# A change to a kernel

A Trainium2 kernel in Tile. Each change is traced through the code before it is run; then its result is given, and at the end why.

## The inputs

From the reference program:

~~~python
D_MODEL = 2048
BATCH = 1
SEQ = 256
DEPTH = 1
MIX_WIDTH = D_MODEL
ATTN_WIDTH = MIX_WIDTH // 2
SSM_WIDTH = MIX_WIDTH - ATTN_WIDTH
HEAD_DIM = 64
N_Q_HEADS = ATTN_WIDTH // HEAD_DIM
KV_RATIO = 8
N_KV_HEADS = N_Q_HEADS // KV_RATIO
KV_DIM = N_KV_HEADS * HEAD_DIM
WINDOW = 128
SSM_GROUP = 16
N_SSM_GROUPS = SSM_WIDTH // SSM_GROUP
STATE = 64
IN_COLS = ATTN_WIDTH + 2 * KV_DIM + SSM_WIDTH
D_FF = ((8 * D_MODEL // 3 + 255) // 256) * 256
CONV_WIDTH = 3
EPS = 1e-6
NEG = -1e30
kernel_name = "hybrid_swa_s5_convffn_sandwich_adaln"
_drawn_inputs = setup_inputs
def setup_inputs(seed: int = 0) -> dict:
    key = jax.random.key(seed)
    ks = jax.random.split(key, 32)
    nrm = jax.random.normal
    G, P, H = N_SSM_GROUPS, STATE, SSM_GROUP
    return {
        "x": nrm(ks[0], (BATCH, SEQ, D_MODEL), jnp.float32),
        "c": nrm(ks[1], (BATCH, D_MODEL), jnp.float32),
        "w_ada": nrm(ks[2], (DEPTH, D_MODEL, 6 * D_MODEL), jnp.float32) * (0.5 * D_MODEL ** -0.5),
        "b_ada": nrm(ks[3], (DEPTH, 6 * D_MODEL), jnp.float32) * 0.02,
        "g_pre_mix": 1.0 + 0.1 * nrm(ks[4], (DEPTH, D_MODEL), jnp.float32),
        "g_post_mix": 1.0 + 0.1 * nrm(ks[5], (DEPTH, D_MODEL), jnp.float32),
        "w_in": nrm(ks[6], (DEPTH, D_MODEL, IN_COLS), jnp.float32) * D_MODEL ** -0.5,
        "attn_sinks": nrm(ks[7], (DEPTH, N_Q_HEADS), jnp.float32),
        "lam_re": -0.5 + 0.01 * nrm(ks[8], (DEPTH, G, P), jnp.float32),
        "lam_im": jnp.pi * jnp.arange(P, dtype=jnp.float32)[None, None, :]
                  + 0.01 * nrm(ks[9], (DEPTH, G, P), jnp.float32),
        "log_step": jax.random.uniform(ks[10], (DEPTH, G), jnp.float32,
                                       minval=math.log(1e-3), maxval=math.log(1e-1)),
        "ssm_b_re": nrm(ks[11], (DEPTH, G, P, H), jnp.float32) * (2 * H) ** -0.5,
        "ssm_b_im": nrm(ks[12], (DEPTH, G, P, H), jnp.float32) * (2 * H) ** -0.5,
        "ssm_c_re": nrm(ks[13], (DEPTH, G, H, P), jnp.float32) * 0.5,
        "ssm_c_im": nrm(ks[14], (DEPTH, G, H, P), jnp.float32) * 0.5,
        "ssm_d": nrm(ks[15], (DEPTH, G, H), jnp.float32),
        "w_glu": nrm(ks[16], (DEPTH, SSM_WIDTH, SSM_WIDTH), jnp.float32) * SSM_WIDTH ** -0.5,
        "g_attn_out": 1.0 + 0.1 * nrm(ks[17], (DEPTH, ATTN_WIDTH), jnp.float32),
        "g_ssm_out": 1.0 + 0.1 * nrm(ks[18], (DEPTH, SSM_WIDTH), jnp.float32),
        "w_out": nrm(ks[19], (DEPTH, MIX_WIDTH, D_MODEL), jnp.float32) * MIX_WIDTH ** -0.5,
        "g_pre_ffn": 1.0 + 0.1 * nrm(ks[20], (DEPTH, D_MODEL), jnp.float32),
        "g_post_ffn": 1.0 + 0.1 * nrm(ks[21], (DEPTH, D_MODEL), jnp.float32),
        "w_up": nrm(ks[22], (DEPTH, D_MODEL, 2 * D_FF), jnp.float32) * D_MODEL ** -0.5,
        "conv_w": nrm(ks[23], (DEPTH, CONV_WIDTH, 2 * D_FF), jnp.float32) * CONV_WIDTH ** -0.5,
        "conv_b": nrm(ks[24], (DEPTH, 2 * D_FF), jnp.float32) * 0.01,
        "w_down": nrm(ks[25], (DEPTH, D_FF, D_MODEL), jnp.float32) * D_FF ** -0.5,
    }
def setup_inputs(seed=0):
    import zlib
    import numpy as np
    out = dict(_drawn_inputs(seed))
    spreads = {}
    factors = {'attn_sinks': 3.227, 'lam_re': 8.0, 'conv_b': 7.389}
    for name, (base, spread) in spreads.items():
        noise = np.random.default_rng([zlib.crc32(name.encode()), seed]).standard_normal(out[name].shape)
        drawn = base * np.exp(spread * noise) if base else spread * noise
        out[name] = __import__('jax').numpy.asarray(drawn.astype(out[name].dtype))
    for name, factor in factors.items():
        out[name] = (out[name] * factor).astype(out[name].dtype)
    return out
~~~

## The kernel

This version passes the check below. Parts that the changes do not touch are left out, as marked.

~~~python
import math
from contextlib import ExitStack
import concourse.bass as bass
import concourse.tile as tile
from concourse import mybir
from concourse._compat import with_exitstack
F32 = mybir.dt.float32
F32R = mybir.dt.float32r
AF = mybir.ActivationFunctionType
ALU = mybir.AluOpType
AX = mybir.AxisListType
PSUM = bass.MemoryType.PSUM
DRAM = bass.MemoryType.DRAM
P = 128
D = 2048
KD = D // P
S = 256
FF = 5632
KF = FF // P
HD = 64
T = 8
NC = S // T
NQ = 32
SH = 16
EPS = 1e-6
NEG = -1e30
LATE = 11
DV = (2, 3)
MAGIC = 12582912.0
TWO_PI = 2.0 * math.pi
TP1 = 6.28125
# ... lines 32 to 42 stand in the diff
               ("g_attn", 8), ("g_ssm", 8), ("sinks", 16), ("lam_re", 32), ("lam_im", 32), ("log_step", 32)):
    C1[_n] = (_off, _w)
    _off += _w
C1W = _off
C1A = C1["lam_re"][0]
def dap(ap, offset, dims):
    return bass.AP(tensor=ap.tensor, offset=ap.offset + offset, ap=[list(d) for d in dims])
@with_exitstack
def decoder_layer(ctx: ExitStack, tc: tile.TileContext, i, out):
    nc = tc.nc
    ctx.enter_context(tc.manual_schedule(engines={mybir.EngineType.SP}))
    V, A, G, PE = nc.vector, nc.scalar, nc.gpsimd, nc.tensor
# ... lines 55 to 67 left out
    const = ctx.enter_context(tc.tile_pool(name="const", bufs=1, reuse_waits="tile"))
    rawp = ctx.enter_context(tc.tile_pool(name="rawp", bufs=6, reuse_waits="tile"))
    keep = ctx.enter_context(tc.tile_pool(name="keep", bufs=1, reuse_waits="tile"))
    dram = ctx.enter_context(tc.tile_pool(name="dram", bufs=1, space=DRAM))
    psum = ctx.enter_context(tc.tile_pool(name="psum", bufs=1, space=PSUM))
    def bank(b, name):
        return psum.tile([P, 512], F32, tag=f"b{b}", name=name)
    cnt = [0]
    def raw(src, cols, name, q=None):
        cnt[0] += 1
        t = rawp.tile([P, 2048], F32, tag="raw", name=f"{name}_{cnt[0]}")
        (q or nc.sync).dma_start(t[:, :cols], src)
        return t
    c1 = const.tile([P, C1A], F32, name="c1")
    nc.sync.dma_start(c1, i["consts"][:, :C1A])
    def col(name):
        o_, w_ = C1[name]
        return c1[:, o_:o_ + w_]
    ident = col("ident")
# ... lines 87 to 92 left out
    stat = const.tile([P, 64], F32, name="stat")
    neg_half = const.tile([P, 2], F32, name="neg_half")
    V.memset(neg_half, -0.5)
    ones = const.tile([P, 32], F32, name="ones")
    V.memset(ones, 1.0)
    sel = const.tile([P, 1], F32, name="sel")
    V.reduce_sum(sel, ident[:, ::32], axis=AX.X)
    csil = const.tile([P, KD], F32, name="csil")
    A.activation(csil, col("cT"), AF.Exp, scale=-1.0)
    V.tensor_scalar_add(csil, csil, 1.0)
    V.reciprocal(csil, csil)
    V.tensor_mul(csil, csil, col("cT"))
    s0 = ExitStack()
    s0.enter_context(tc.manual_schedule(engines={mybir.EngineType.Pool}))
# ... lines 107 to 113 stand in the diff
    bp1 = const.tile([P, 6 * KD], F32, name="bp1")
# ... lines 115 to 128 stand in the diff
    def rstd_of(dst, sums, width, n):
        V.tensor_scalar(dst, sums, 1.0 / n, EPS, ALU.mult, ALU.add)
        G.tensor_tensor(dst, dst, neg_half[:, :width], ALU.pow)
    def act_scale(dst, src, s_):
        A.activation(dst, src, AF.Copy, scale=s_)
    act = ctx.enter_context(tc.tile_pool(name="act", bufs=1, reuse_waits="tile"))
    s1 = ExitStack()
    s1p = ExitStack()
    p1 = s1.enter_context(tc.tile_pool(name="p1", bufs=1, reuse_waits="tile"))
    p2b = s1.enter_context(tc.tile_pool(name="p2b", bufs=1, reuse_waits="tile"))
    p2 = s1p.enter_context(tc.tile_pool(name="p2", bufs=1, reuse_waits="tile", side="right"))
    hT = [act.tile([P, 8, S], F32, tag=f"A{j}", name=f"hT{j}") for j in range(2)]
    xsq = p1.tile([P, 2, D], F32, tag="Z0", name="xsq")
    czd = p2.tile([P, 2048], F32, tag="X", name="czd")
    rbc = czd[:, 1664:1664 + S]
    for tt in range(2):
        V.tensor_tensor_reduce(xsq[:, tt], x0[:, tt], x0[:, tt], 1.0, 0.0, ALU.mult, ALU.add, accum_out=stat[:, tt:tt + 1])
    t1 = p1.tile([P, 4096], F32, tag="Z1", name="t1")
# ... lines 147 to 160 left out
    G.tensor_tensor(edt, e_col, log_dt, ALU.pow)
    rstd_of(stat[:, 2:4], stat[:, 0:2], 2, D)
    for tt in range(2):
        for k in range(0, KD, 4):
            ps = bank(4 + (k // 4) % 2, "ps_xt")
            for kk in range(4):
                PE.transpose(ps[:, kk * P:(kk + 1) * P], x0[:, tt, (k + kk) * P:(k + kk + 1) * P], ident)
            A.copy(hT[k // 8][:, k % 8:k % 8 + 4, tt * P:(tt + 1) * P], ps.rearrange("p (a b) -> p a b", a=4))
    def norm_rows(dst, r, ps):
        for tt in range(2):
            diag = xsq[:, 0, tt * P:(tt + 1) * P]
# ... lines 172 to 183 stand in the diff
    ld_win(0)
    ld_ada(1)
    b_in = tmp1(2, NQ, SH)
    nc.sync.dma_start(b_in, i["ssm_b"])
    b_re, b_im = b_in[:, 0], b_in[:, 1]
    mag, ang, nn, rr, ab, sn, cs = (tmp1(NQ) for _ in range(7))
    dt = edt
    V.tensor_mul(mag, lr, dt)
    G.tensor_tensor(mag, e_col, mag, ALU.pow)
# ... lines 193 to 204 left out
    A.activation(cs, ab, AF.Sin, scale=-1.0, bias=half_pi)
# ... lines 206 to 225 left out
    den, t0, am1, fr, fi = (tmp1(NQ) for _ in range(5))
# ... lines 227 to 271 left out
        ps = bank(7, "ps_wt")
# ... lines 273 to 278 left out
    bd = p2b.tile([P, 2, NQ, 2 * SH], F32, tag="V", name="bd")
    G.memset(bd, 0.0)
    dd = p2.tile([P, 2, 3 * P], F32, tag="s", name="dd", bufs=2)[:, 0, :P].rearrange("p (a b) -> p a b", a=T)
    G.dma_start(dd, i["d_diag"])
    mask = p2.tile([P, 2 * P], F32, name="mask")
    G.dma_start(mask, i["mask"])
    c_in = czd[:, 0:1024].rearrange("p (a b c) -> p a b c", a=2, b=NQ)
    ztmp = czd[:, 1152:1664].rearrange("p (a b c) -> p a b c", a=QN, b=T)
    ld_win(1)
    nc.sync.dma_start(c_in, i["ssm_c"])
    Z = []
    def z_chunk(qc, e=G, ztmp=ztmp):
        if qc == 0:
            Z.extend(p1.tile([P, NQ, T, SH], F32, tag=f"Z{r}", name=f"Z{r}") for r in range(2))
        qs = slice(qc * QN, (qc + 1) * QN)
        pr, pi, pn = (pw[r][:, qs, :T] for r in range(3))
# ... lines 295 to 302 stand in the diff
    def ld_winb(k4):
        wb[k4] = raw(i["w_in_b"][k4], 2048, "winb")
    def proj_a(k, cts):
        hk = hT[k // 8][:, k % 8]
# ... lines 307 to 341 stand in the diff
        for k in range(-1, KD):
            n = k + 1
            if n == 2:
                sv = ExitStack()
                sv.enter_context(tc.manual_schedule(engines={mybir.EngineType.DVE}))
            turn = W_AT.index(k) if k in W_AT else None
            if 1 < n < KD:
# ... lines 349 to 363 stand in the diff
                    w_turn(turn, 0)
                proj_a(k, range(8, 11))
                if turn is not None:
                    w_turn(turn, 1)
                proj_a(k, range(11, 14))
            if n == 2:
                sc_re, sc_im, sc_t = a8[0][:, :, 0], a8[1][:, :, 1], a8[1][:, :, 0]
                G.tensor_copy(sc_re[:, :, 0], pw[0][:, :, T])
                G.tensor_copy(sc_im[:, :, 0], pw[1][:, :, T])
                for m in (1, 2, 4):
                    t = sc_t[:, :, :m]
                    sr = sc_re[:, :, m - 1:m].to_broadcast([P, NQ, m])
                    si = sc_im[:, :, m - 1:m].to_broadcast([P, NQ, m])
# ... lines 377 to 380 left out
                    G.tensor_sub(orr, orr, t)
                    G.tensor_mul(oi, zr, si)
                    G.tensor_mul(t, zi, sr)
                    G.tensor_add(oi, oi, t)
                G.tensor_copy(a8[0][:, :, 1], sc_re)
                G.tensor_scalar_mul(a8[1][:, :, 0], sc_im, -1.0)
            if n in W_AT:
                w_chunk(W_AT.index(n), V)
            if n == W_AT[-1] + 1:
                for g2 in range(2):
                    A.copy(bd[g2 * HD:(g2 + 1) * HD, :, :, g2 * SH:(g2 + 1) * SH], bb[g2 * HD:(g2 + 1) * HD])
                kd = p1.tile([P, P, T], F32, tag="bb", name="kd")
                ztmp2 = kd[:, :P // 2].rearrange("p (a b c) d -> p a b (c d)", a=QN, b=T)
            if n in Z_AT:
                z_chunk(Z_AT.index(n), V, ztmp2)
# ... lines 396 to 404 stand in the diff
        row = dram.tile(list(src.shape), F32, name=f"row_{cnt[0]}")
        nc.gpsimd.dma_start(row, src)
        return row
# ... lines 408 to 414 stand in the diff
    def proj_held(acc, held, tt, n):
        tk = slice(tt * P, (tt + 1) * P)
        half, n2 = n // 2, n % 2
        for _, kk, nk, hi, lo, wh, wl, of in held:
            if of == half:
                for a_, b_, last in ((hi, wh, False), (hi, wl, False), (lo, wh, True)):
                    PE.matmul(acc[tt * 4 + n], lhsT=a_[:, tk], rhs=b_[:, n2 * 512:(n2 + 1) * 512],
                              start=False, stop=(kk == nk - 1 and last))
    def proj_tokens(acc, kk, nk, hi, lo, wh, wl, half, tts=(0, 1)):
        for tt in tts:
            tk = slice(tt * P, (tt + 1) * P)
            for a_, b_, first, last in ((hi, wh, True, False), (hi, wl, False, False), (lo, wh, False, True)):
                for n2 in range(2):
                    PE.matmul(acc[tt * 4 + half * 2 + n2], lhsT=a_[:, tk], rhs=b_[:, n2 * 512:(n2 + 1) * 512],
                              start=(kk == 0 and first), stop=(kk == nk - 1 and last))
    s1m = ExitStack()
    s1m.enter_context(tc.manual_schedule(engines={mybir.EngineType.PE}))
# ... lines 432 to 446 stand in the diff
        pairs.append((ps[:, 2 * P:2 * P + 2], part, vec * KD + m))
    def cols():
        res, part, o = pairs.pop(0)
        ada_cols(part, 2, res)
        A.copy(ada[:, o:o + 2], res)
    accB = []
    def mm_winb(k4, kk):
        if k4 + kk == 0:
            accB.extend(bank(b, f"accB{b}") for b in (5, 6))
        wt = wb[k4]
        k = 4 * k4 + kk
        for ct in range(4):
            PE.matmul(accB[ct // 2][:, (ct % 2) * S:(ct % 2 + 1) * S], lhsT=wt[:, kk * 512 + ct * P:kk * 512 + (ct + 1) * P],
                      rhs=hT[k // 8][:, k % 8], start=(k == 0 and ct % 2 == 0), stop=(k == KD - 1), skip_group_check=True)
    uT = act.tile([P, 2, T, 4, NC], F32, tag="B0", name="uT")
    ud = dram.tile([2, T, SH, 8, 4 * NC], F32, name="ud")
    U = act.tile([P, 2, 8, 4, NC], F32, tag="B1", name="U")
    for b in range(4):
        m4 = 2 * b % 4
        (A.copy if b % 2 == 0 else V.tensor_copy)(
            uT[:, b // 2, ::-1, m4:m4 + 2].rearrange("p j m c -> p m j c"), accA[b].rearrange("p (m c j) -> p m j c", m=2, j=T))
# ... lines 468 to 471 left out
    kT = p2.tile([P, S], F32, name="kT")
    vT = p2.tile([P, 3 * P], F32, tag="pT", name="vT", bufs=2)[:, :S]
    A.copy(kT, accA[4][:, :S])
    A.copy(vT, accA[4][:, S:])
    qT = p2.tile([P, 8, S], F32, tag="X", name="qT")
    def q_tiles(b, e):
        e(qT[:, 2 * b:2 * b + 2].rearrange("p a b -> p (a b)"), (accA[5], accA[6], *accB)[b])
    q_tiles(0, V.tensor_copy)
# ... lines 480 to 493 stand in the diff
            for r in range(2):
                for q4 in range(4):
                    q = (half * 4 + q8) * 4 + q4
                    PE.matmul(ps[q4 * 32:(q4 + 1) * 32, q8 * P:(q8 + 1) * P], lhsT=bd[:, r, q],
                              rhs=Z[r][:, q].rearrange("p a b -> p (a b)"), start=(r == 0), stop=(r == 1),
# ... lines 499 to 511 stand in the diff
    def v_bank(vb):
        ps = bank((2, 3, 4, 7)[vb], "ps_v")
        for b4 in range(4):
            for q4 in range(4):
                q, g2 = vb * 8 + (b4 // 2) * 4 + q4, b4 % 2
                PE.matmul(ps[32 * q4:32 * q4 + 32, b4 * P:(b4 + 1) * P], lhsT=u_of(2 * q + g2),
                          rhs=W[:, q, :, g2 * HD:(g2 + 1) * HD], start=True, stop=True, tile_position=(0, 32 * q4),
                          skip_group_check=True)
        V.tensor_copy(vt(vb).rearrange("p (q r) (g s) -> p q r g s", q=2, g=2),
                      ps.rearrange("p (q g r s) -> p q r g s", q=2, g=2, r=2))
    def v_turn(vb):
        if vb == 0:
            Vs.append(p2b.tile([P, NQ, 2, NC], F32, tag="V", name="Vs"))
        ps = bank((2, 3, 4, 7)[vb], "ps_vtr")
# ... lines 526 to 532 left out
    def scan(n):
        XB = Vs[0].rearrange("p q r (b i) -> p q r b i", b=NB)
        for st in range(steps[0], steps[0] + n):
            if st < NI - 1:
                i_ = st + 1
                s1_, s2_ = st1[:, :, :, :NB], st2[:, :, :, :NB]
                V.tensor_mul(s1_, XB[:, :, :, :, i_ - 1], a8[0][:, :, :, :1].to_broadcast([P, NQ, 2, NB]))
                V.tensor_mul(s2_, XB[:, :, ::-1, :, i_ - 1], a8[1][:, :, :, :1].to_broadcast([P, NQ, 2, NB]))
                V.tensor_add(s1_, s1_, XB[:, :, :, :, i_])
                V.tensor_add(XB[:, :, :, :, i_], s1_, s2_)
            else:
                b_ = st - NI + 2
                c_ = XB[:, :, :, b_ - 1, NI - 1:NI]
                V.tensor_mul(st1, a8[0], c_.to_broadcast([P, NQ, 2, NI]))
                V.tensor_mul(st2, a8[1], c_[:, :, ::-1].to_broadcast([P, NQ, 2, NI]))
                V.tensor_add(st1, st1, st2)
                V.tensor_add(XB[:, :, :, b_], XB[:, :, :, b_], st1)
        steps[0] += n
    X2 = []
    CH = NC // 2
    def x2_half(ch):
        if ch == 0:
            X2.extend(act.tile([P, NQ // 2, 2, 2, NC], F32, tag=t, name=f"X2{t}") for t in ("A0", "B0"))
            for half in range(2):
                G.memset(X2[half], 0.0)
        c0 = max(ch * CH, 1)
        for half in range(2):
            for g2 in range(2):
                rows = slice(g2 * HD, (g2 + 1) * HD)
                (V.tensor_copy if ch and g2 else A.copy)(
                    X2[half][rows, :, :, g2, c0:(ch + 1) * CH],
                    Vs[0][rows, half * 16:half * 16 + 16, :, c0 - 1:(ch + 1) * CH - 1])
    M = []
    def toeplitz():
# ... lines 567 to 573 stand in the diff
        pss[hp] = [bank(((0, 1), (5, 6))[hp > 3 and hp % 2][h2], "ps_s") for h2 in range(2)]
        for qs, ks, os_ in ((slice(0, P), slice(0, P), slice(0, P)), (slice(P, S), slice(0, S), slice(P, 3 * P))):
            for h2 in range(2):
                rows = slice(h2 * HD, (h2 + 1) * HD)
                PE.matmul(pss[hp][h2][:, os_], lhsT=qT[rows, hp, qs], rhs=kT[rows, ks], start=True, stop=True,
                          tile_position=(h2 * HD, 0), skip_group_check=True)
    def att_max(hp):
        if hp > 1 and hp % 3 == 2:
            s_ = prob[hp] = p1.tile([P, 2, 3 * P], F32, tag="bb", name="s_")
        else:
            s_ = prob[hp] = p2.tile([P, 2, 3 * P], F32, tag="s", name="s_", bufs=2)
        st = ast[:, hp]
        for h2 in range(2):
            sink = col("sinks")[:, hp + 8 * h2:hp + 8 * h2 + 1]
            for b, bs in ((0, slice(0, P)), (1, slice(P, 3 * P))):
# ... lines 589 to 595 left out
    def att_norm(hp):
        st, s_ = ast[:, hp], prob[hp]
        V.tensor_add(st[:, :, 2:4], st[:, :, 2:4], st[:, :, 4:6])
        V.reciprocal(st[:, :, 2:4], st[:, :, 2:4])
        for h2 in range(2):
            for b, bs in ((0, slice(0, P)), (1, slice(P, 3 * P))):
                V.tensor_scalar_mul(s_[:, h2, bs], s_[:, h2, bs], st[:, h2, 2 + b:3 + b])
    def pv(hp, heads=(0, 1)):
        s_ = prob[hp]
        pT = pts.setdefault(hp, [])
        for h2 in heads:
            psp = bank((4, 3 if hp < 4 else 4 if hp < 6 else 6)[h2], "ps_p")
            for b in range(3):
                PE.transpose(psp[:, b * P:(b + 1) * P], s_[:, h2, b * P:(b + 1) * P], ident)
            pT.append(p2.tile([P, 3 * P], F32, tag="pT", name="pT", bufs=2))
            A.copy(pT[h2], psp[:, :3 * P])
    def att_out(hp):
        pT = pts.pop(hp)
        o = bank(7, "ps_o")
        for tk, kt, pb, first, last in ((slice(0, P), 0, 0, True, True), (slice(P, S), 0, 1, True, False),
                                        (slice(P, S), 1, 2, False, True)):
            for h2 in range(2):
                rows = slice(h2 * HD, (h2 + 1) * HD)
                PE.matmul(o[rows, tk], lhsT=vtok[:, kt, rows], rhs=pT[h2][:, pb * P:(pb + 1) * P], start=first, stop=last,
                          tile_position=(0, h2 * HD), skip_group_check=True)
        A.copy(qT[:, hp], o[:, :S])
    zys = []
    psy = {}
    def y_mu(yb, n4s=range(4)):
        if yb not in psy:
            psy[yb] = bank((2, 3)[yb % 2], "ps_y")
        for n4 in n4s:
            for g4 in range(4):
                g = 4 * (yb * 4 + n4) + g4
                PE.matmul(psy[yb][32 * g4:32 * g4 + 32, n4 * P:(n4 + 1) * P], lhsT=u_of(g), rhs=M[0][:, g % 8, :, g // 8], start=(n4 == 0),
                          stop=False, tile_position=(0, 32 * g4), skip_group_check=True)
    def y_cx(yb, n4s=range(4)):
        if yb == 0 and n4s[0] == 0:
            zys.append(p2b.tile([P, 2, T, 8, SH], F32, tag="V", name="zy"))
        ps = psy[yb]
        for n4 in n4s:
            n = yb * 4 + n4
            cs_ = slice(n4 * P, (n4 + 1) * P)
            for r in range(2):
                for q2 in range(2):
                    q = 2 * n + q2
                    PE.matmul(ps[HD * q2:HD * q2 + HD, cs_], lhsT=X2[q // 16][:, q % 16, r].rearrange("p a b -> p (a b)"),
                              rhs=Z[r][:, q].rearrange("p a b -> p (a b)"), start=False, stop=(r == 1),
                              tile_position=(0, HD * q2), skip_group_check=True)
    def y_block(yb, n4s=range(4)):
        y_mu(yb, n4s)
        y_cx(yb, n4s)
    def y_out(yb):
        ps = psy.pop(yb)
        n8 = (yb % 2) * 4
        V.tensor_copy(zys[0][:, yb // 2, :, n8:n8 + 4].rearrange("p j n h -> p n j h"),
                      ps.rearrange("p (n j h) -> p n j h", n=4, j=T))
    zTs = []
    def z_part(n):
        if n == 0:
            zTs.append(act.tile([P, 2, 4, NC, T], F32, tag="A1", name="zT"))
        zT = zTs[0]
        ps = bank(n % 2, "ps_z")
        for jj in range(4):
# ... lines 660 to 668 stand in the diff
            third.append(p2.tile([P, 2, 3 * P], F32, tag="s", name="s_sq", bufs=2).rearrange("p a b -> p (a b)"))
        sq_sum, scr = third[0][:, :S], third[0][:, S:2 * S]
        if m == 0:
            G.tensor_mul(sq_sum, qT[:, m], qT[:, m])
        else:
            G.tensor_mul(scr, qT[:, m], qT[:, m])
            G.tensor_add(sq_sum, sq_sum, scr)
    mh = [None, None]
    ml = [None, None]
    def sum_rows(ps, sq, m=0, first=None, last=None):
        first = m == 0 if first is None else first
        last = m == 7 if last is None else last
        for tt in range(2):
            PE.matmul(ps[:, tt:tt + 1], lhsT=sq[:, tt * P:(tt + 1) * P], rhs=ones[:, :1], start=(first and tt == 0),
                      stop=last, skip_group_check=True)
    def att_highs(m0, m1):
        if m0 == 0:
            mh[0] = [pz.tile([P, S], F32R, tag=f"mh{m}", name="mh0") for m in range(8)]
        for m in range(m0, m1):
            A.activation(mh[0][m], qT[:, m], AF.Copy, scale=col("g_attn")[:, m:m + 1])
    def att_lows(m0, m1):
        if m0 == 0:
            ml[0] = act.tile([P, 8, S], F32R, tag="A0", name="ml0")
        for m in range(m0, m1):
            V.scalar_tensor_tensor(ml[0][:, m], qT[:, m], col("g_attn")[:, m:m + 1], mh[0][m].bitcast(F32), ALU.mult,
                                   ALU.subtract)
    def B(k4, *kks):
        for kk in kks:
# ... lines 697 to 709 stand in the diff
    pv(0)
    B(0, 2)
# ... lines 712 to 802 stand in the diff
    att_out(4)
    att_norm(6)
# ... lines 805 to 821 stand in the diff
    s2 = ExitStack()
    hilo = ctx.enter_context(tc.tile_pool(name="hilo", bufs=5, reuse_waits="tile"))
    hilox = s2.enter_context(tc.tile_pool(name="hilox", bufs=3, reuse_waits="tile"))
    pz = s2.enter_context(tc.tile_pool(name="pz", bufs=1, reuse_waits="tile"))
    nhl = [0]
    def hl(src, name, last=False, e="av"):
# ... lines 828 to 831 left out
        split(h, l, src, e)
        return h, l
    outs_, out_w = [], {}
    def ld_out():
        outs_.append(raw(i["w_out"][len(outs_)], 2048, "wout"))
    def out_hl(n):
        out_w[n // 2, n % 2] = hl(outs_[n // 2][:, (n % 2) * 1024:(n % 2 + 1) * 1024], "wout")
    ssm = act.tile([P, 8, S], F32, tag="B1", name="ssm")
    nrm = const.tile([P, 4, 2], F32, name="nrm")
    psg = {}
    def glu_mm(ct, ks=range(8)):
        if ct not in psg:
            psg[ct] = bank((0, 4, 2, 3)[ct % 4], "ps_g")
# ... lines 845 to 852 stand in the diff
    att_out(6)
    glu_mm(1)
# ... lines 855 to 867 stand in the diff
        if ct in (0, 1, 3, 4):
            do()
        sqs[ct] = pz.tile([P, S], F32, tag="sq0" if ct == 0 else "sq", name="sqs", bufs=1 if ct == 0 else 2)
        for m in {0: (0, 1, 2), 1: (3, 4, 5), 2: (6, 7)}.get(ct, ()):
            att_square(m)
        if ct < 4:
            att_highs(2 * ct, 2 * ct + 2)
            att_lows(2 * ct, 2 * ct + 2)
        if ct == 4:
            psq_a = bank(1, "psq_a")
# ... lines 878 to 882 left out
        A.activation(sqs[ct], ssm[:, ct], AF.Square)
        if 0 < ct < 7:
            G.tensor_add(sqs[0], sqs[0], sqs[ct])
        for n in ((0,), (1, 2), (3,))[ct - 5] if ct > 4 else ():
            out_hl(n)
    p3 = s2.enter_context(tc.tile_pool(name="p3", bufs=1, reuse_waits="tile"))
    TAIL = 3
    acc = [bank(b, f"mix{b}") for b in range(6)]
    held = []
# ... lines 892 to 908 left out
    for tt in range(2):
        diags.append(p3.tile([P, P], F32, tag="diag", name="diag", bufs=2))
        V.tensor_scalar_mul(diags[tt], ident, nrm[:, 3, tt:tt + 1])
    out_proj(2, 0)
    ps = bank(6, "r_ssm")
# ... lines 914 to 923 left out
    def ssm_half(m):
        for mm in (m, m + 1):
            V.scalar_tensor_tensor(ssm[:, mm], ssm[:, mm], col("g_ssm")[:, mm:mm + 1], r_ssm, ALU.mult, ALU.mult)
            mh[1].append(pz.tile([P, S], F32R, tag=f"mh{mm}", name="mh1"))
            split(mh[1][mm], ml[1][:, mm], ssm[:, mm])
    G1 = None
    nw = 9
    for k in range(3, KD):
        while len(outs_) < min(k + 3, KD):
            ld_out()
            if late_ada:
                ld()
        while nw < min(2 * k + 6, 2 * KD):
            out_hl(nw)
            nw += 1
        out_proj(k, 0)
        out_proj(k, 1)
        if 3 < k < 8:
# ... lines 942 to 948 stand in the diff
            V.tensor_add(g1c, ada[:, GT_M * KD:(GT_M + 1) * KD], bp1[:, GT_M * KD:(GT_M + 1) * KD])
            V.tensor_mul(g1c, g1c, col("g_post_mix"))
            G1 = []
        elif G1 is not None and len(G1) == 0 and k > 6:
            G1 = [dram.tile([P, KD], F32, name="g1_row")]
            nc.sync.dma_start(G1[0], g1c)
        elif G1 is not None and len(G1) == 1:
            G1.append(p3.tile([P, D], F32, name="G1"))
            nc.sync.dma_start(G1[1], dap(G1[0], 0, [[0, P], [1, D]]))
    G1 = G1[1]
    ld(len(late_ada))
    while ada_in:
        do()
    V.tensor_add(scale[:, 1], ada[:, SC_F * KD:(SC_F + 1) * KD], bp1[:, SC_F * KD:(SC_F + 1) * KD])
    V.tensor_mul(scale[:, 1], scale[:, 1], col("g_pre_ffn"))
# ... lines 964 to 978 left out
    def add_bank(tt, n, prod, dst, o):
        sl = slice(n * 512, (n + 1) * 512)
        V.scalar_tensor_tensor(dst[:, tt, sl], prod[:, sl], stat[:, o + 5:o + 6], x1[:, tt, sl], ALU.mult, ALU.add)
    def finish_rows(pool, tt, acc, Gr, dst, o, eps, store):
        cnt[0] += 1
        prod = rawp.tile([P, D], F32, tag="raw", name=f"prod_{cnt[0]}")
# ... lines 985 to 990 left out
        for n in range(4):
            if n < DV[tt]:
                add_bank(tt, n, prod, dst, o)
            else:
                sl = slice(n * 512, (n + 1) * 512)
# ... lines 996 to 1001 left out
    prods = [rawp.tile([P, D], F32, tag="raw", name=f"prod{tt}") for tt in range(2)]
# ... lines 1003 to 1005 left out
        for kk in range(4):
# ... lines 1007 to 1016 left out
    def up_mm(f, vg, parts):
        ps = bank((2 * f + vg) % 6, "ps_u")
        for half in range(2):
            wh, wl = parts[half]
            for k in range(8):
                kk, ks = half * 8 + k, slice(k * P, (k + 1) * P)
# ... lines 1023 to 1088 left out
    ps = bank(6, "ps_rn")
# ... lines 1090 to 1094 left out
    p4 = ctx.enter_context(tc.tile_pool(name="p4", bufs=1, reuse_waits="tile"))
    rbc = p4.tile([P, S], F32, name="rbc")
    A.copy(rbc, ps[:, :S])
    s1m.close()
    V, A, G = free
# ... lines 1100 to 1108 left out
    def up_tile(f, vg, y):
        n_ = 2 * f + vg + 2
        if 2 < n_ < 2 * KF:
            ups.append(hl_up(n_ // 2, n_ % 2))
        ps = up_mm(f, vg, ups.pop(0)) if f else early[vg]
        u = p4.tile([P, S], F32, tag=f"y{vg}", name="u", bufs=3)
        A.copy(u, ps[:, S:])
        V.tensor_add(u, u, ps[:, :S])
        if f < LATE:
            V.tensor_mul(u, u, rbc)
        w_ = cw[:, vg, f]
        A.activation(y, u[:, :S], AF.Identity, scale=w_[:, 2:3], bias=w_[:, 3:4])
        V.scalar_tensor_tensor(y[:, 1:], u[:, :S - 1], w_[:, 1:2], y[:, 1:], ALU.mult, ALU.add)
        V.scalar_tensor_tensor(y[:, 2:], u[:, :S - 2], w_[:, 0:1], y[:, 2:], ALU.mult, ALU.add)
    def norm_h2(m):
        t = ffa[:, LATE + m]
        h, l = h2_of(m)
        V.tensor_add(t, h.bitcast(F32), l.bitcast(F32))
# ... lines 1127 to 1133 stand in the diff
    def shift_cols(part, res, m):
        ada_cols(part, 2, res)
        o = SH_F * KD + m
        V.tensor_add(shift[:, 1, m:m + 2], res, col("bT")[:, o:o + 2])
    def add_shift():
        for m in range(KD):
            h, l = h2_of(m)
            t, s_ = ffa[:, LATE + m], shift[:, 1, m:m + 1]
            A.activation(h, t, AF.Identity, bias=s_)
            V.scalar_tensor_tensor(l, t, s_, h.bitcast(F32), ALU.add, ALU.subtract)
    def late_sum(n):
        f, vg = LATE - 1 - n // 2, n % 2
        t = raw(i["w_up_t"][f, vg], 2048, "wupt")
        V.tensor_tensor_reduce(t, t, shbc[0], 1.0, 0.0, ALU.mult, ALU.add, accum_out=rlate[:, vg, f:f + 1])
# ... lines 1148 to 1155 left out
    for f in range(KF):
        if f == LATE:
            add_shift()
        for vg in range(2):
# ... lines 1160 to 1167 left out
            if n < 2 * LATE:
# ... lines 1169 to 1172 left out
                elif n < KD:
                    shift_cols(*shp)
                    if n == KD - 1:
# ... lines 1176 to 1179 left out
                        shbc.append(row_bcast(to_row(shr), keep.tile([P, D], F32, tag="cbc", name="shbc")))
# ... lines 1181 to 1189 left out
    held = []
# ... lines 1191 to 1199 left out
            G2 = row_bcast(to_row(g2c), act.tile([P, D], F32, tag="A0", name="G2"))
# ... lines 1201 to 1215 left out
def _layout(x, c, w_ada, b_ada, g_pre_mix, g_post_mix, w_in, attn_sinks, lam_re, lam_im, log_step, ssm_b_re, ssm_b_im,
# ... lines 1217 to 1221 left out
    def cols(v):
        return v.reshape(-1, P).T
    def rows(v):
        return v.reshape(P, KD)
    def state(v):
        return v.reshape(NQ, 2, HD).transpose(1, 2, 0).reshape(P, NQ)
    pair = np.concatenate([np.concatenate([np.arange(HD) + h * HD for h in (m, m + 8)]) for m in range(8)])
    feat = np.arange(1024).reshape(8, 8, SH).transpose(0, 2, 1).reshape(-1)
    zfeat = (np.arange(2)[:, None, None, None] * 32 + np.arange(4)[None, :, None, None]
             + np.arange(8)[None, None, :, None] * 4) * SH + np.arange(SH)
    zfeat = zfeat.reshape(-1)
    parts = {
        "cT": c[0].reshape(P, KD), "ident": np.eye(P, dtype=f32),
        "bT": np.concatenate([(rows if v in (GT_M, GT_F) else cols)(b_ada[0][v * D:(v + 1) * D]) for v in range(6)], axis=1),
        "g_pre_mix": cols(g_pre_mix[0]),
        "g_pre_ffn": cols(g_pre_ffn[0]), "g_post_mix": rows(g_post_mix[0]), "g_post_ffn": rows(g_post_ffn[0]), "g_attn": cols(g_attn_out[0][pair]),
        "g_ssm": cols(g_ssm_out[0][zfeat]), "sinks": np.broadcast_to(attn_sinks[0][None], (P, 16)),
        "lam_re": state(lam_re[0]), "lam_im": state(lam_im[0]),
        "log_step": state(np.broadcast_to(log_step[0][:, None], (64, HD))),
# ... lines 1241 to 1252 stand in the diff
    a["w_in_a"] = np.concatenate([wu, wk, wv, wq[:, :512]], axis=1).reshape(KD, P, 1792)
    def state4(v):
        return v.reshape(NQ, 2, HD, SH).transpose(1, 2, 0, 3).reshape(P, 1, NQ, SH)
    a["ssm_b"] = np.concatenate([state4(v) for v in (ssm_b_re[0], ssm_b_im[0])], axis=1)
    a["ssm_c"] = np.concatenate([state4(v.transpose(0, 2, 1)) for v in (ssm_c_re[0], ssm_c_im[0])], axis=1)
    d = np.zeros((64, SH, SH), f32)
    d[:, np.arange(SH), np.arange(SH)] = ssm_d[0]
    a["d_diag"] = d.reshape(T, P, SH).transpose(1, 0, 2)
    a["w_in_b"] = wq[:, 512:].reshape(4, 4, P, 512).transpose(0, 2, 1, 3).reshape(4, P, 2048)
    qi, kj = np.arange(P)[:, None], np.arange(P)[None, :]
    own, prev = np.where(kj <= qi, 0.0, NEG), np.where(kj > qi, 0.0, NEG)
    a["mask"] = np.concatenate([prev, own], axis=1).astype(f32)
    wg = w_glu[0][zfeat][:, zfeat]
    a["w_glu"] = wg.reshape(8, P, 4, 2, P).transpose(2, 1, 3, 0, 4).reshape(4, P, 2048)
    rows = np.concatenate([pair, 1024 + zfeat])
# ... lines 1268 to 1288 left out
~~~

## The check

Each version is built for the chip and then run in the instruction-level simulator with its race detector on. The run must end, and the outputs must be finite and agree with the reference within bounds. A version can fail by a data race, a semaphore race, a deadlock, NaN or inf, wrong values, a read of memory that it has not written, or a refusal by the build. The simulator fills memory that was never written with NaN and refuses most reads of bytes that still belong to an earlier tile. Tile gives a tile its slot at its first write; tiles of one tag take their slots in the order in which the code first writes them, while other ready work may be reordered; a deadlock over slots is found when the kernel is built.

## Change 1, to the kernel above

~~~diff
--- before.py
+++ after.py
@@ -32,11 +32,9 @@
 TP2 = 0.0019350051879882812
 TP3 = TWO_PI - TP1 - TP2
 SH_M, SC_M, GT_M, SH_F, SC_F, GT_F = range(6)
-PAIRS = [((SC_M, m), (SH_M, m)) for m in range(KD)]
-PAIRS += [((v, m), (v, m + 1)) for v, n in ((GT_M, KD), (SC_F, 4), (SH_F, KD)) for m in range(0, n, 2)]
-PAIR = {p: n for n, p in enumerate(PAIRS)}
-SINGLES = [(v, m) for v in (SC_F, GT_F) for m in range(KD) if not any((v, m) in p for p in PAIRS)]
-SINGLE = {g: n for n, g in enumerate(SINGLES)}
+W_AT = (2, 3, 4, 5, 6, 7, 8, 9)
+Z_AT = (10, 11, 12, 13, 14)
+ON_PE = {(v, m) for v, n in ((SH_M, KD), (GT_M, 10), (SH_F, KD)) for m in range(n)} | {(SC_M, m) for m in (0, 1, *Z_AT)}
 C1 = {}
 _off = 0
 for _n, _w in (("cT", 16), ("ident", 128), ("bT", 96), ("g_pre_mix", 16), ("g_pre_ffn", 16), ("g_post_mix", 16), ("g_post_ffn", 16),
@@ -107,7 +105,7 @@
     after = []
     ada = const.tile([P, 6 * KD], F32, name="ada")
     def ada_granule(vec, m, cbc):
-        return ada_sum(vec, m, raw(i["w_ada"][SINGLE[vec, m]], 2048, f"ada{vec}"), cbc)
+        return ada_sum(vec, m, raw(i["w_ada"][vec, m], 2048, f"ada{vec}"), cbc)
     def ada_sum(vec, m, t, cbc):
         dst = ada[:, vec * KD + m:vec * KD + m + 1]
         return nc.vector.tensor_tensor_reduce(t, t, cbc, 1.0, 0.0, ALU.mult, ALU.add, accum_out=dst)
@@ -115,14 +113,13 @@
     V.tensor_scalar_add(bp1, col("bT"), 1.0)
     shift = const.tile([P, 2, KD], F32, name="shift")
     scale = const.tile([P, 2, KD], F32, name="scale")
-    def ld_pair(*p):
-        return [raw(i["w_adap"][PAIR[p], hh], 2048, f"ada{p[0][0]}") for hh in range(2)]
     def ada_mm(ts, ps):
-        for kc in range(KD):
-            j = kc % 4
-            PE.matmul(ps[32 * j:32 * j + 32, :2 * P], lhsT=csil[:, kc:kc + 1].to_broadcast([P, 32]),
-                      rhs=ts[kc // 8][:, kc % 8 * 2 * P:(kc % 8 + 1) * 2 * P], start=(kc < 4), stop=(kc >= KD - 4),
-                      tile_position=(0, 32 * j), skip_group_check=True)
+        for v, t in enumerate(ts):
+            for kc in range(KD):
+                j = kc % 4
+                PE.matmul(ps[32 * j:32 * j + 32, v * P:(v + 1) * P], lhsT=csil[:, kc:kc + 1].to_broadcast([P, 32]),
+                          rhs=t[:, kc * P:(kc + 1) * P], start=(kc < 4), stop=(kc >= KD - 4), tile_position=(0, 32 * j),
+                          skip_group_check=True)
     def ada_cols(part, n, dst):
         for v in range(n):
             PE.matmul(dst[:, v:v + 1], lhsT=part[:, v * P:(v + 1) * P], rhs=sel, start=True, stop=True, skip_group_check=True)
@@ -172,12 +169,23 @@
             V.tensor_scalar_mul(diag, ident, r[:, tt:tt + 1])
             PE.matmul(ps[:, tt * P:(tt + 1) * P], lhsT=ones[:, :1].to_broadcast([P, P]), rhs=diag, start=True, stop=True)
         A.copy(dst, ps[:, :S])
-    norm_rows(rbc, stat[:, 2:4], bank(7, "ps_rn"))
+    norm_rows(rbc, stat[:, 2:4], bank(6, "ps_rn"))
+    x_place = keep.tile([P, 2, D], F32, tag="x", name="x_place")
+    kdz = x_place[:, 0]
+    cbc = [x_place[:, 1]]
+    cdiag = xsq[:, 1]
+    for kc in range(KD):
+        A.activation(cdiag[:, kc * P:(kc + 1) * P], ident, AF.Copy, scale=csil[:, kc:kc + 1])
+    def c_part(n):
+        ps, sl = bank(7, "ps_c"), slice(n * 512, (n + 1) * 512)
+        PE.matmul(ps, lhsT=ones[:, :1].to_broadcast([P, P]), rhs=cdiag[:, sl], start=True, stop=True)
+        A.copy(cbc[0][:, sl], ps)
     KZ = (T - 1) * SH * T
-    kdd = dram.tile([P, KZ + P * T], F32, name="kdd")
-    adaA, winA = {}, {}
+    md = dram.tile([T, P, P * T], F32, name="md")
+    scA, shA, winA = {}, {}, {}
     def ld_ada(k):
-        adaA[k] = ld_pair((SC_M, k), (SH_M, k))
+        scA[k] = raw(i["w_ada"][SC_M, k], 2048, "scm")
+        shA[k] = raw(i["w_ada"][SH_M, k], 2048, "shm")
     def ld_win(k):
         winA[k] = raw(i["w_in_a"][k], 1792, "win")
     ld_ada(0)
@@ -295,8 +303,6 @@
         cr_, ci_ = c_in[:, 0, qs], c_in[:, 1, qs]
         cmul(Z[0][:, qs], bp(pr), bp(pi), bm(cr_), bm(ci_), ALU.subtract, ztmp, e)
         cmul(Z[1][:, qs], bp(pn), bp(pr), bm(cr_), bm(ci_), ALU.subtract, ztmp, e)
-    W_AT = (2, 3, 4, 5, 6, 7, 8, 9)
-    Z_AT = (10, 11, 12, 13, 14)
     Z_AT_G = (10, 11, 12)
     accA = [bank(b, f"accA{b}") for b in range(7)]
     wb = {}
@@ -307,35 +313,52 @@
         for ct in cts:
             PE.matmul(accA[ct // 2][:, (ct % 2) * S:(ct % 2 + 1) * S], lhsT=winA[k][:, ct * P:(ct + 1) * P], rhs=hk,
                       start=(k == 0 and ct % 2 == 0), stop=(k == KD - 1), skip_group_check=True)
-    late_ada = [g for g in SINGLES if g[0] == SC_F]
-    late_pairs = [p for p in PAIRS if p[0][0] == GT_M or p[0] in ((SC_F, 0), (SC_F, 2))]
+    late_ada = [(v, m) for v in (GT_M, SC_F) for m in range(KD) if (v, m) not in ON_PE]
+    late_pairs = [(GT_M, m) for m in range(KD) if (GT_M, m) in ON_PE]
     ada_in, pair_in = [], []
     def ld(n=1):
         for vec, m in late_ada[:n]:
-            ada_in.append((vec, m, raw(i["w_ada"][SINGLE[vec, m]], 2048, f"ada{vec}")))
+            ada_in.append((vec, m, raw(i["w_ada"][vec, m], 2048, f"ada{vec}")))
         del late_ada[:n]
     def ldp():
-        p = late_pairs.pop(0)
-        pair_in.append((p[0], ld_pair(*p)))
+        for vec, m in late_pairs[:2]:
+            pair_in.append((vec, m, raw(i["w_ada"][vec, m], 2048, f"ada{vec}")))
+        del late_pairs[:2]
     scn = keep.tile([P, D], F32, tag="cbc", name="scn")
     a8 = [scn[:, r * 512:(r + 1) * 512].rearrange("p (q r i) -> p q r i", q=NQ, r=2) for r in range(2)]
     adap = {}
+    loads = "p d w p w p w d p d d w d p d d d d d g g g g d d d d".split()
+    def pump(n=1):
+        for what in loads[:n]:
+            {"w": lambda: ld_winb(len(wb)), "p": ldp, "d": ld, "g": ld_glu}[what]()
+        del loads[:n]
+    wg_ = []
+    def ld_glu():
+        wg_.append(raw(i["w_glu"][len(wg_)], 2048, "wglu"))
     def ada_part(n):
         ps = bank(7, "ps_ada")
-        ada_mm(adaA.pop(n), ps)
-        part = p2.tile([P, 3 * P], F32, tag="pT", name="part", bufs=2)[:, :2 * P]
+        sc, sh = scA.pop(n), shA.pop(n)
+        if (SC_M, n) in ON_PE:
+            ts = [sh, sc]
+        else:
+            ts = [sh]
+            ada_sum(SC_M, n, sc, cbc[0])
+        ada_mm(ts, ps)
+        w = len(ts) * P
+        part = p2.tile([P, 3 * P], F32, tag="pT", name="part", bufs=2)[:, :w]
         with tc.high_priority():
-            A.copy(part, ps[:, :2 * P])
-        adap[n] = ps, part
+            A.copy(part, ps[:, :w])
+        adap[n] = ps, part, len(ts)
     def h_col(n):
-        ps, part = adap.pop(n)
-        res = ps[:, 2 * P:2 * P + 2]
-        ada_cols(part, 2, res)
+        ps, part, nt = adap.pop(n)
+        res = ps[:, 2 * P:2 * P + nt]
+        ada_cols(part, nt, res)
         with tc.high_priority():
             hk = hT[n // 8][:, n % 8]
-            V.tensor_scalar(scale[:, 0, n:n + 1], res[:, 0:1], bp1[:, SC_M * KD + n:SC_M * KD + n + 1],
+            sc = res[:, 1:2] if nt > 1 else ada[:, SC_M * KD + n:SC_M * KD + n + 1]
+            V.tensor_scalar(scale[:, 0, n:n + 1], sc, bp1[:, SC_M * KD + n:SC_M * KD + n + 1],
                             col("g_pre_mix")[:, n:n + 1], ALU.add, ALU.mult)
-            V.tensor_add(shift[:, 0, n:n + 1], res[:, 1:2], col("bT")[:, SH_M * KD + n:SH_M * KD + n + 1])
+            V.tensor_add(shift[:, 0, n:n + 1], res[:, 0:1], col("bT")[:, SH_M * KD + n:SH_M * KD + n + 1])
             V.scalar_tensor_tensor(hk, hk, scale[:, 0, n:n + 1], rbc, ALU.mult, ALU.mult)
             A.activation(hk, hk, AF.Identity, bias=shift[:, 0, n:n + 1])
     with tc.manual_schedule(engines={mybir.EngineType.PE}):
@@ -349,15 +372,24 @@
                 ld_ada(n)
                 ld_win(n)
             if k == 0:
-                proj_a(k, range(9))
+                c_part(0)
+                proj_a(k, range(5))
+                c_part(1)
+                proj_a(k, range(5, 9))
+            elif k == 1:
+                c_part(3)
+                proj_a(k, range(2))
             if n < KD:
                 ada_part(n)
             if k > 0:
-                proj_a(k, range(5))
+                proj_a(k, range(2 if k == 1 else 0, 5))
             elif k == 0:
-                proj_a(k, range(9, 14))
+                proj_a(k, range(9, 13))
             if n < KD:
                 h_col(n)
+            if k == 0:
+                c_part(2)
+                proj_a(k, range(13, 14))
             if k > 0:
                 proj_a(k, range(5, 8))
                 if turn is not None:
@@ -396,9 +428,7 @@
             if n in Z_AT_G:
                 z_chunk(len(Z_AT) + Z_AT_G.index(n))
             if n == KD - 1:
-                ld_winb(0)
-                ldp()
-                ld_winb(1)
+                pump(4)
         sv.close()
     def to_row(src):
         cnt[0] += 1
@@ -408,7 +438,7 @@
     def row_bcast(row, dst):
         nc.gpsimd.dma_start(dst, dap(row, 0, [[0, P], [1, D]]))
         return dst
-    c_row = to_row(csil)
+    c_row = to_row(cbc[0][:1, :])
     def split(hi, lo, src, e="av"):
         (A.copy if e[0] == "a" else V.tensor_copy)(hi, src)
         (V if e[1] == "v" else G).tensor_sub(lo, src, hi.bitcast(F32))
@@ -432,15 +462,16 @@
     free = V, A, G
     V, A, G = (in_order(e) for e in free)
     after.extend((V, A, G))
-    cbc = []
     def do():
         after[0].no_earlier(ada_sum(*ada_in.pop(0), cbc[0]))
+        pump()
     parts = const.tile([P, 3, 2 * P], F32, tag="pw", name="parts")
     pairs, npair = [], [0]
     def pair():
-        (vec, m), ts = pair_in.pop(0)
+        (vec, m, t0), (_, _, t1) = pair_in.pop(0), pair_in.pop(0)
         ps = bank(7, "ps_ada")
-        ada_mm(ts, ps)
+        ada_mm((t0, t1), ps)
+        pump()
         part = parts[:, npair[0] % 3]
         npair[0] += 1
         A.copy(part, ps[:, :2 * P])
@@ -480,14 +511,12 @@
     q_tiles(1, A.copy)
     for half in range(2):
         nc.sync.dma_start(U[:, half].rearrange("p g m c -> p g (m c)"), ud[half].rearrange("j h g x -> (j h) g x"))
-    ldp()
     vtok = p2.tile([P, 2, P], F32, name="vtok")
     def v_tok():
         ps = bank(4, "ps_vt")
         for tt in range(2):
             PE.transpose(ps[:, tt * P:(tt + 1) * P], vT[:, tt * P:(tt + 1) * P], ident)
         A.copy(vtok.rearrange("p a b -> p (a b)"), ps[:, :2 * P])
-    kdz = []
     def k_half(half):
         ps = bank((7, 0)[half], "ps_k")
         for q8 in range(4):
@@ -499,13 +528,13 @@
                               tile_position=(0, 32 * q4), skip_group_check=True)
         hs = slice(half * 4, half * 4 + 4)
         if half == 0:
-            kdz.append(keep.tile([P, 2, D], F32, tag="x", name="kdz")[:, 0])
-            G.memset(kdz[0][:, :KZ], 0.0)
-        kk = kdz[0][:, KZ:KZ + P * T].rearrange("p (x o) -> p x o", o=T)
+            G.memset(kdz[:, :KZ], 0.0)
+        kk = kdz[:, KZ:KZ + P * T].rearrange("p (x o) -> p x o", o=T)
         A.copy(kk[:, :, hs].rearrange("p x o -> p o x"), ps.rearrange("p (o x) -> p o x", o=4))
         V.tensor_add(kk[:, :SH, hs], kk[:, :SH, hs], dd[:, hs].rearrange("p o x -> p x o"))
         if half:
-            nc.gpsimd.dma_start(kdd, kdz[0][:, :KZ + P * T])
+            for n in range(T):
+                nc.gpsimd.dma_start(md[n], kdz[:, n * SH * T:n * SH * T + P * T])
     Vs = []
     def vt(vb):
         return W[:, vb * 8:vb * 8 + 2].rearrange("p a b c -> p (a b) c")
@@ -567,7 +596,7 @@
         M.append(p1.tile([P, 8, P, 8], F32, tag="WM", name="M"))
         for g in range(8):
             nc.gpsimd.dma_start(M[0][:, g].rearrange("p x o -> p (x o)"),
-                                dap(kdd, g * SH * (KZ + P * T), [[SH * T, T], [KZ + P * T, SH], [1, P * T]]))
+                                dap(md, g * SH * P * T, [[P * P * T, T], [P * T, SH], [1, P * T]]))
     ast = p2.tile([P, 8, 2, 6], F32, name="ast")
     pss, prob, pts = {}, {}, {}
     def att_scores(hp):
@@ -660,9 +689,6 @@
             PE.transpose(ps[:, jj * P:(jj + 1) * P], zys[0][:, n // 2, (n % 2) * 4 + jj].rearrange("p a b -> p (a b)"), ident)
         A.activation(zT[:, n // 2, :, :, (n % 2) * 4:(n % 2) * 4 + 4].rearrange("p a c j -> p (a c) j"),
                      ps.rearrange("p (j m) -> p m j", j=4), AF.Gelu_apprx_tanh)
-    wg_ = []
-    def ld_glu():
-        wg_.append(raw(i["w_glu"][len(wg_)], 2048, "wglu"))
     third = []
     def att_square(m):
         if m == 0:
@@ -697,13 +723,14 @@
             mm_winb(k4, kk)
     k_half(0)
     att_scores(0)
+    B(0, 0)
+    pair()
     att_max(0)
-    B(0, 0)
     k_half(1)
     v_tok()
-    pair()
     B(0, 1)
     cols()
+    do()
     att_norm(0)
     for vb in range(4):
         v_bank(vb)
@@ -712,91 +739,82 @@
     for vb in range(4):
         v_turn(vb)
     toeplitz()
-    ld_winb(2)
     att_scores(1)
     att_max(1)
+    B(0, 3)
+    pump()
+    scan(2)
     pair()
-    B(0, 3)
-    scan(2)
+    att_out(0)
+    B(1, 0)
     cols()
-    ldp()
-    B(1, 0)
-    att_out(0)
     att_norm(1)
     scan(2)
     pv(1)
     att_scores(2)
     B(1, 1, 2)
-    ldp()
     att_max(2)
     scan(2)
-    pair()
     B(1, 3)
-    cols()
-    ld_winb(3)
-    B(2, 0)
+    pump()
     att_out(1)
     att_norm(2)
     scan(2)
-    B(2, 1)
+    B(2, 0)
     pv(2)
     att_scores(3)
-    ldp()
+    B(2, 1)
+    pair()
     att_max(3)
     scan(2)
-    pair()
     B(2, 2)
     cols()
+    att_out(2)
     B(2, 3)
-    att_out(2)
+    pump()
     att_norm(3)
     x2_half(0)
     x2_half(1)
-    cbc.append(row_bcast(c_row, keep.tile([P, D], F32, tag="cbc", name="cbc")))
-    ldp()
+    do()
+    pv(3)
+    y_mu(0)
+    B(3, 0)
     pair()
-    B(3, 0)
+    do()
+    B(3, 1)
     cols()
-    pv(3)
-    B(3, 1)
-    pair()
-    ldp()
+    y_mu(1)
     B(3, 2)
-    cols()
-    y_mu(0)
     att_out(3)
+    do()
     B(3, 3)
-    ldp()
-    pair()
-    q_tiles(2, A.copy)
-    q_tiles(3, V.tensor_copy)
+    pump()
     y_cx(0)
     y_out(0)
-    cols()
-    y_mu(1)
-    att_scores(4)
+    q_tiles(2, A.copy)
+    q_tiles(3, A.copy)
+    do()
     y_cx(1)
     y_out(1)
+    att_scores(4)
     att_scores(5)
+    pair()
     att_max(4)
-    ldp()
-    pair()
+    do()
     y_block(2, (0, 1))
+    cols()
     att_max(5)
-    cols()
     att_scores(6)
     att_norm(4)
     pv(4, (0,))
+    do()
     y_block(2, (2, 3))
     y_out(2)
     pv(4, (1,))
     att_norm(5)
-    ldp()
-    ld_glu()
-    pair()
+    do()
     z_part(0)
     y_block(3, (0, 1))
-    cols()
     att_max(6)
     att_scores(7)
     pv(5, (0,))
@@ -805,17 +823,14 @@
     z_part(1)
     y_block(3, (2, 3))
     y_out(3)
-    ld_glu()
+    do()
     att_max(7)
     pv(5, (1,))
-    pair()
-    ld_glu()
-    ld()
     zf = zTs[0].rearrange("p n m c j -> p (n m) (c j)")
     z_part(2)
-    cols()
+    att_norm(7)
+    do()
     z_part(3)
-    att_norm(7)
     pv(6)
     att_out(5)
     s1.close()
@@ -845,8 +860,6 @@
         for k in ks:
             PE.matmul(psg[ct][:, :S], lhsT=wg_[ct // 2][:, (ct % 2 * 8 + k) * P:(ct % 2 * 8 + k + 1) * P], rhs=zf[:, k],
                       start=(k == 0), stop=(k == 7))
-    ld_glu()
-    ld()
     glu_mm(0, range(4))
     pv(7)
     glu_mm(0, range(4, 8))
@@ -855,13 +868,12 @@
     att_out(7)
     psq = bank(7, "psq_s")
     sqs = {}
+    pump(2)
     for ct in range(8):
         if ct > 1:
             glu_mm(ct)
         if ct in (1, 3, 5, 6, 7):
             ld_out()
-        if ct in (1, 3):
-            ld()
         sg = pz.tile([P, S], F32, tag="sg", name="sg", bufs=2)
         A.activation(sg, psg.pop(ct)[:, :S], AF.Sigmoid)
         V.tensor_mul(ssm[:, ct], sg, zf[:, ct])
@@ -942,7 +954,7 @@
             ssm_half(2 * k - 8)
         if ada_in:
             do()
-        if k == 5:
+        if k == 11:
             x1 = ld_x("x1")
         if G1 is None:
             g1c = p3.tile([P, KD], F32, name="g1c")
@@ -1127,7 +1139,7 @@
         V.tensor_mul(t, t, rbc)
     def shift_pair(m):
         ps = bank(7, "ps_ada")
-        ada_mm(ld_pair((SH_F, m), (SH_F, m + 1)), ps)
+        ada_mm([raw(i["w_ada"][SH_F, m + v], 2048, "ada") for v in range(2)], ps)
         part = parts[:, m // 2 % 3]
         A.copy(part, ps[:, :2 * P])
         return part, ps[:, 2 * P:2 * P + 2], m
@@ -1241,12 +1253,13 @@
     }
     a["consts"] = np.concatenate([parts[n] for n in C1], axis=1)
     a["x"] = x[0].reshape(2, P, D).transpose(1, 0, 2)
-    def granule(v, m):
-        w = w_ada[0][:, v * D:(v + 1) * D]
-        return w[:, m::KD] if v in (GT_M, GT_F) else w[:, m * P:(m + 1) * P]
-    a["w_adap"] = np.array([np.concatenate([granule(*g).reshape(P, KD, P) for g in p], axis=2).reshape(P, 2, D).transpose(1, 0, 2)
-                            for p in PAIRS])
-    a["w_ada"] = np.array([granule(*g).T for g in SINGLES])
+    ga = []
+    for v in range(6):
+        for m in range(KD):
+            w = w_ada[0][:, v * D:(v + 1) * D]
+            w = (w[:, m::KD] if v in (GT_M, GT_F) else w[:, m * P:(m + 1) * P]).reshape(P, KD, P)
+            ga.append((w if (v, m) in ON_PE else w.transpose(2, 1, 0)).reshape(P, D))
+    a["w_ada"] = np.array(ga).reshape(6, KD, P, D)
     w = w_in[0]
     wq, wk, wv, wu = w[:, :1024][:, pair], w[:, 1024:1152], w[:, 1152:1280], w[:, 1280:]
     wu = wu[:, feat]
~~~

### Trace

1. Hunks in order.
 - Constants: `PAIRS`/`SINGLES` go; `W_AT`, `Z_AT`, `ON_PE` come.
 - `ada_granule` index; `ld_pair` removed; `ada_mm` loops over 128-column tiles.
 - `norm_rows` moves to bank 6. New `x_place` (keep, tag "x"), `kdz`, `cbc`, `cdiag` in `xsq[:, 1]`, `c_part` on bank 7, DRAM `md`.
 - `ld_ada`, `late_ada`, `late_pairs`, `ldp`, `loads`/`pump`, `ada_part`, `h_col`.
 - k loop: `c_part` calls and new `proj_a` ranges.
 - `c_row` source; `do`/`pair` now pump; `kdz`/`md` in `k_half` and `toeplitz`.
 - Main sequence: `pair`, `cols`, `do`, `pump`, `att_out` reordered.
 - `x1` load at k == 11; `shift_pair`; host layout.

2. Does the `cbc` order match the new weights? The host writes non-`ON_PE` granules as `w.transpose(2, 1, 0)`, so row = column of w and free index = kc*128+p. `cdiag` block kc is ident scaled by `csil[:, kc]`, and ones times it gives `cbc[q, kc*128+p] = csil[p, kc]`. They agree. `ON_PE` granules stay [p, kc*128+col], which `t[:, kc * P:(kc + 1) * P]` reads. Closed.

3. In `ada_mm`, does v = 1 with `start=(kc < 4)` spoil v = 0? The Trainium skill's PSUM page says the first matmul of a group clears written bits over bank × quadrant and not data. By v = 1 all 16 kc of v = 0 are done, so nothing adds to columns 0–127 again. Closed.

4. `h_col`: with two tiles ts = [sh, sc], so res column 0 is shift and column 1 scale; with one tile the scale comes from `ada[:, SC_M*KD+n]`, written by `ada_sum`. First such n is 2. `c_part` runs 0 and 1 at k = 0, 2 at the end of k = 0, 3 at the start of k = 1, all before `ada_part(2)`. `cbc` is whole by then.

5. `proj_a` ranges: k = 0 gives 0–4, 5–8, 9–12, 13; k = 1 gives 0–1, 2–4, 5–7, 8–10, 11–13; every later k covers 0–13. Even ct comes before its odd partner at k = 0, so start flags hold. No `c_part` falls between `ada_part(n)` and `h_col(n)`, so bank 7 is not asked for while `ps_ada` of the k loop is open. Closed.

6. `md`: write n takes `kdz` columns n*128 to n*128+1024; the last ends at 896+1024 = 1920, inside 2048. The read takes md[n][g*16+h], the same bytes that the old `kdd` address n*128 + (g*16+h)*1920 gave. Closed.

7. Are lists ever popped empty? `loads` holds 5 p, 14 d, 4 w, 4 g. `pump(4)` gives two pairs, one d, w0. First `pair` pumps w1, first `do` pumps p, the pump after B(0, 3) w2, second `pair` d, the next pump p. Third `pair` and the pump after B(2, 3) give two d; the `do` after `x2_half` gives w3 just before B(3, 0). Later pops find at least one entry; the last four `do()` calls before `s1.close()` bring the four g. `pump(2)` and ct 0, 1 bring d 11–14; ct 0, 1, 3, 4 use them. Live raw tiles in program order reach 6 after earlier consumers, the slot count. Closed.

8. Is `cbc` read after `x1` takes tag "x"? 22 late granules less 14 leave 8. With 5 `wout` tiles loaded before, one more comes with each k from 3, so k = 3..10 load and do one each; one trip later still ends with the `do()` at k = 11 that stands before `ld_x`. Lines 892 to 908 are left out, as are any later users of `c_row`; nothing is assumed of them.

9. Now bank 7 in the main sequence. `pair()` takes `ps = bank(7, "ps_ada")` and stores `ps[:, 2 * P:2 * P + 2]` in `pairs`. `cols()` later writes that slice by `PE.matmul` and copies it out with `A.copy(ada[:, o:o + 2], res)`. So `ps_ada` lives from `pair()` to `cols()`. Tag b7 has one slot: `tile_pool(name="psum", bufs=1, ...)`. Does anything between ask for bank 7?
 - First interval: `att_max(0)`, `k_half(1)` (bank 0), `v_tok` (bank 4), B(0, 1) (banks 5, 6), `cols`. No.
 - Second interval: `pair()`, `att_out(0)`, `B(1, 0)`, `cols()`. `att_out` has `o = bank(7, "ps_o")` and its first act is a matmul into it. Yes.

10. Following the second interval. The `s1m` block puts PE under `manual_schedule`, and it closes only at `s1m.close()` far below, so PE issues in code order: `ada_mm` into `ps_ada`, `att_out(0)` matmuls into `ps_o`, B(1, 0), then `ada_cols` into `ps_ada`. The first `att_out` matmul needs b7's slot, so it waits for `ps_ada` to be released. That release depends on all of its accessors, including the `ada_cols` matmuls and the ScalarE copy of res. Those matmuls stand behind the waiting `att_out` matmul on the same engine. The wait is a ring. Could a second slot help? bufs is 1, and the same tag gives the same slot. In the old order `cols()` stood before `att_out(0)`, so this interval did not exist.

11. Remaining intervals: third has `att_max(3)`, `scan`, B(2, 2); fourth `do`, B(3, 1); fifth `att_max(4)`, `do`, `y_block(2, (0, 1))` on bank 2. None touches bank 7. Only the second closes the ring.

12. Weighing: layouts, counts, `md` and `cbc` hold as printed. The `ps_ada` / `ps_o` ring on tag b7 does not depend on timing, because PE order is fixed, and a slot cycle is found at build time. It would be met before any value is computed. The forecast is a deadlock.

Verdict before the run: it deadlocks (chance of passing: 3 in 100).

### Result

The version deadlocked.

~~~text
DeadlockException: Deadlock detected!
Tile X2A0_1946 (needed by I-1948, InstMemset from kernel.py::58) is waiting for a slot of tag 'A0' of pool 'act' (bufs=1); all of that tag's slots are held by hT0_107.
Tile ps_o_1732 (needed by I-1733, InstMatmult from kernel.py::648) is waiting for a slot of tag 'b7' of pool 'psum' (bufs=1); all of that tag's slots are held by ps_ada_1696.
Tile ada2_62_1813 (needed by I-1814, InstDMACopy from kernel.py::77) is waiting for a slot of tag 'raw' of pool 'rawp' (bufs=6); all of that tag's slots are held by ada2_57_1532, ada2_58_1534, ada2_60_1729, ada2_61_1811, winb_56_1462, winb_59_1686.
If the tiles on a line above must be live at the same time, raise bufs= for their tag or give some of them another tag.
  line 1298, in kernel: with tile.TileContext(nc, schedule_with_timeline_sim=True) as tc:
~~~

## Trying a fix

Step 10 found this ring: ps_o_1732 is `att_out(0)` asking for b7, and ps_ada_1696 is the second `pair()` still awaiting `cols()`. Tiles X2A0_1946 and ada2_62_1813 wait downstream for `B(1, ...)`. Running `cols()` before `att_out(0)` frees the bank.

~~~diff
--- before.py
+++ after.py
@@ -746,7 +746,7 @@
     scan(2)
     pair()
-    att_out(0)
     B(1, 0)
     cols()
+    att_out(0)
     att_norm(1)
     scan(2)
~~~

With `cols()` first, every accessor of `ps_ada` precedes the first write of `ps_o` on PE. `att_out(0)` still precedes `pv(1)`, so tag "pT" keeps two tiles. After `B(1, 3)` frees `winb_56`, the pump brings the raw tiles to exactly six. No other printed pair interval takes bank 7. The main risk is a later fault in left-out lines that this deadlock hid. Chance of passing: 85 in 100.

The patched version passed the check.

The pass confirms the ring and its cure on tag b7; the patched version was not run on a chip. It gives up only the change's use of `att_out(0)` as PE work between `pair()` and `cols()`. By the same reading, putting `att_out(0)` before `pair()` would also keep bank 7 out of the interval, but that was not run. "every accessor of `ps_ada` precedes the first write of `ps_o` on PE" is too wide: `A.copy(ada[:, o:o + 2], res)` runs on ScalarE, and `ps_o` waits for it.

## Why change 1 failed

The rule comes from the code and Tile's behaviour: a tile of a one-slot tag keeps its slot until its last accessor has run, and under `manual_schedule` PE keeps code order. A second tile of the tag written on PE before the first tile's remaining PE writes therefore waits for work queued behind it. Before the change `cols()` stood ahead of `att_out(0)`, which protected these lines.

On a chip. The build stops while the instructions are being ordered, so no program exists and nothing reaches a chip.

The trace in hindsight. The forecast was right, and steps 9 and 10 decided it. The raw-tile count of step 7, which step 12 takes over in its "counts", is false, though harmlessly. Its "reach 6 after earlier consumers" misses one place: `pump(4)` at k = 14 asks for six raw tiles while `winA[15]`, read only at k = 15, is still live, which makes seven. The last load then waits for the `proj_a` calls at k = 15, which need no later load, so this is a wait and not a ring, and the patched version keeps it. From the first `pair()` to `s1.close()` the peak is 6. The failing version stopped at the build, so its run tested no values; the patched version's pass bears out the layouts, `md` and `cbc` together, none of them alone.

To carry over. When calls are reordered under a manual schedule, list for each tag whose slots are all taken every request for a slot between the first write and the last access of the tile that must free it, including accesses deferred through a list such as `pairs`. Such a request closes a ring if one of the remaining accesses stands behind it in an engine's order or depends on work that does.
